# A change to a kernel

A Trainium2 kernel in Tile for eight cores. Each change is traced through the code before it is run; then its result is given, and at the end why.

## The inputs

From the reference program:

~~~python
D_MODEL = 1024
BATCH = 1
SEQ = 256
DEPTH = 4
N_MIXERS = 3
N_A = (DEPTH + 2) // 3
N_B = (DEPTH + 1) // 3
N_C = DEPTH // 3
CONV_WIDTH = 3
RET_HEADS = 4
RET_DK = D_MODEL // RET_HEADS
RET_DV = 2 * RET_DK
RET_VDIM = RET_HEADS * RET_DV
RET_CHUNK = 128
ROPE_BASE = 10000.0
SGU_HALF = 3 * D_MODEL
SGU_GROUPS = 4
SGU_GD = SGU_HALF // SGU_GROUPS
SGU_CHUNK = 128
N_EXPERTS = 16
N_GROUPS = 4
EXPERTS_PER_GROUP = N_EXPERTS // N_GROUPS
TOP_K = 2
D_EXPERT = D_MODEL // 2
PLE_DIM = 256
ALPHA = (2 * DEPTH) ** 0.25
BETA = (8 * DEPTH) ** -0.25
LN_EPS = 1e-5
kernel_name = "hybrid_conv_retention_sgu_moe_deepnorm"
_drawn_inputs = setup_float32
def setup_float32(seed: int = 0) -> dict:
    key = jax.random.key(0)
    ks = jax.random.split(key, 24)
    def nrm(k, shape, scale):
        return jax.random.normal(k, shape, jnp.float32) * scale
    return {
        "x": nrm(ks[0], (BATCH, SEQ, D_MODEL), 1.0),
        "p": nrm(ks[1], (DEPTH, BATCH, SEQ, PLE_DIM), 1.0),
        "a_w_in": nrm(ks[2], (N_A, D_MODEL, 3 * D_MODEL), D_MODEL ** -0.5),
        "a_conv_w": nrm(ks[3], (N_A, CONV_WIDTH, D_MODEL), CONV_WIDTH ** -0.5),
        "a_w_out": nrm(ks[4], (N_A, D_MODEL, D_MODEL), D_MODEL ** -0.5 * BETA),
        "b_w_in": nrm(ks[5], (N_B, D_MODEL, 2 * D_MODEL + 2 * RET_VDIM), D_MODEL ** -0.5),
        "b_w_out": nrm(ks[6], (N_B, RET_VDIM, D_MODEL), RET_VDIM ** -0.5 * BETA),
        "c_w_in": nrm(ks[7], (N_C, D_MODEL, 2 * SGU_HALF), D_MODEL ** -0.5),
        "c_ln_g": 1.0 + nrm(ks[8], (N_C, SGU_HALF), 0.02),
        "c_ln_b": nrm(ks[9], (N_C, SGU_HALF), 0.02),
        "c_w_s": nrm(ks[10], (N_C, SGU_GROUPS, SGU_CHUNK, SGU_CHUNK), 0.5 * SGU_CHUNK ** -0.5),
        "c_b_s": 1.0 + nrm(ks[11], (N_C, SGU_GROUPS, SGU_CHUNK), 0.1),
        "c_w_out": nrm(ks[12], (N_C, SGU_HALF, D_MODEL), SGU_HALF ** -0.5 * BETA),
        "router_w": nrm(ks[13], (D_MODEL, N_EXPERTS), D_MODEL ** -0.5),
        "router_b": nrm(ks[14], (N_EXPERTS,), 0.01),
        "moe_w_gate": nrm(ks[15], (DEPTH, N_EXPERTS, D_MODEL, D_EXPERT), D_MODEL ** -0.5),
        "moe_w_up": nrm(ks[16], (DEPTH, N_EXPERTS, D_MODEL, D_EXPERT), D_MODEL ** -0.5),
        "moe_w_down": nrm(ks[17], (DEPTH, N_EXPERTS, D_EXPERT, D_MODEL), D_EXPERT ** -0.5 * BETA),
        "ln_g": 1.0 + nrm(ks[18], (DEPTH, 2, D_MODEL), 0.02),
        "ln_b": nrm(ks[19], (DEPTH, 2, D_MODEL), 0.02),
        "ple_w_proj": nrm(ks[20], (DEPTH, PLE_DIM, D_MODEL), PLE_DIM ** -0.5),
        "ple_w_gate": nrm(ks[21], (DEPTH, D_MODEL, D_MODEL), D_MODEL ** -0.5),
        "ple_b_gate": nrm(ks[22], (DEPTH, D_MODEL), 0.02),
    }
def setup_float32(seed=0):
    import zlib
    import numpy as np
    out = dict(_drawn_inputs(seed))
    spreads = {}
    factors = {'c_ln_g': 26.394, 'c_ln_b': 22.346, 'ple_b_gate': 3.499}
    for name, (base, spread) in spreads.items():
        noise = np.random.default_rng([zlib.crc32(name.encode()), seed]).standard_normal(out[name].shape)
        drawn = base * np.exp(spread * noise) if base else spread * noise
        out[name] = __import__('jax').numpy.asarray(drawn.astype(out[name].dtype))
    for name, factor in factors.items():
        out[name] = (out[name] * factor).astype(out[name].dtype)
    return out
def setup_inputs():
    return {k: jnp.asarray(v).astype(jnp.bfloat16) for k, v in setup_float32(0).items()}
~~~

## The kernel

This version passes the check below. Parts that the changes do not touch are left out, as marked.

~~~python
import numpy as np
import ml_dtypes
import concourse.bass as bass
from concourse import mybir
BF = mybir.dt.bfloat16
F32 = mybir.dt.float32
HF = mybir.dt.float16
AF = mybir.ActivationFunctionType
ALU = mybir.AluOpType
DEPTH_DMA = 3
NSLOT = 14
PE, DV, AC, AT, X = "PE", "DVE", "ACT", "AT", "X"
XCH = 1.9
G8 = [list(range(8))]
DEPTH = 4
ALPHA = (2 * DEPTH) ** 0.25
EPS = 1e-5
ALL = ("core_a", "core_b", "hbm")
def input_shard_spec():
    return {
        "a_conv_w": (None, None, ALL),
        "a_w_out": (None, ALL, None),
# ... lines 23 to 38 left out
    sel = np.zeros((128, 16), np.float32)
# ... lines 40 to 62 left out
def kernel(tc, ins, outs):
    nc = tc.nc
    out = outs[0]
    V, S, T = nc.vector, nc.scalar, nc.tensor
# ... lines 67 to 73 left out
    apid = nc.scalar.partition_id()
    from contextlib import ExitStack
    with ExitStack() as st:
        cst = st.enter_context(tc.sbuf_pool(name="cst", bufs=1))
        wp = st.enter_context(tc.sbuf_pool(name="wp", bufs=NSLOT))
        act = st.enter_context(tc.sbuf_pool(name="act", bufs=1))
        psum = st.enter_context(tc.psum_pool(name="ps", bufs=4))
        cur = [0]
        def ps(shape, dt=F32, name="ps"):
            return psum.tile(shape, dt, tag=f"ps{cur[0]}", name=name)
        loads = []
        def load(dst, src):
            d = nc.sync.dma_start(out=dst, in_=src)
            depth = DEPTH_DMA + (len(loads) < 40)
            if len(loads) >= depth:
                tc.add_manual_dep(d.ins, loads[-depth].ins.name,
                                  mybir.DependencyInfo(mybir.DependencyClass.Sync, mybir.DependencyReason.DATA),
                                  reason="bound the loads in flight")
            loads.append(d)
        sent = [None]
        def exchange(dst, src, c, kind, **pat):
            with tc.collective(replica_groups=G8, shared_outs=[dst], sems=1, stream=f"{kind}{c}") as cc:
                n = cc.remote_dma_broadcast_einops(dst, src, remote_sem=cc.sems[0], **pat)
                cc.wait_inc(cc.sems[0], n, acquire=[dst])
                if sent[0] is not None:
                    tc.add_manual_dep(cc.last_trigger.ins, sent[0].ins.name,
                                      mybir.DependencyInfo(mybir.DependencyClass.NoSync, mybir.DependencyReason.DATA),
                                      reason="sends in the order written")
                sent[0] = cc.last_trigger
        xr = cst.tile([128, 2, 1024], BF, name="xr")
        nc.scalar.dma_start(out=xr[:], in_=ins["x"][0].rearrange("(c p) d -> p c d", p=128))
        misc = cst.tile([128, 400], BF, name="misc")
        nc.scalar.dma_start(out=misc[:], in_=misc_d[:, :])
        ident, sel, trilm, ones = misc[:, 0:128], misc[:, 128:144], misc[:, 144:272], misc[:, 272:400]
        identh = cst.tile([128, 128], HF, name="identh")
        V.tensor_copy(out=identh[:], in_=ident)
        aident = cst.tile([128, 128], F32, name="aident")
        V.tensor_scalar(out=aident[:], in0=ident, scalar1=ALPHA, scalar2=None, op0=ALU.mult)
        bgr = cst.tile([10, 128], BF, name="bgr")
        nc.scalar.dma_start(out=bgr[0:4, :], in_=ins["ple_b_gate"][:, :])
        nc.scalar.dma_start(out=bgr[4:10, :], in_=ins["a_conv_w"].rearrange("l w c -> (l w) c"))
        def own_residual(c):
            xres[c] = act.tile([128, 8, 16], F32, tag=f"xres{c}", name=f"xres{c}")
            V.tensor_copy(out=xres[c][:], in_=xT[c][:, :, bass.ds(vpid * 16, 16)])
        xT = [None, None]
        xres = [None, None]
        for c in range(2):
            pt = ps([128, 8, 128], BF)
            for k in range(8):
                T.transpose(pt[:, k, :], xr[:, c, k * 128:(k + 1) * 128], ident)
            xT[c] = act.tile([128, 8, 128], HF, tag=f"xT{c}", bufs=2, name=f"xT{c}")
            V.tensor_copy(out=xT[c][:, 0:4], in_=pt[:, 0:4])
            S.copy(out=xT[c][:, 4:8], in_=pt[:, 4:8])
            own_residual(c)
        pt = ps([128, 10], BF)
        T.transpose(pt[:], bgr[:], ident[0:10, 0:10])
        bgT = cst.tile([128, 10], F32, name="bgT")
        V.tensor_copy(out=bgT[:, 4:10], in_=pt[:, 4:10])
        V.tensor_scalar(out=bgT[:, 0:4], in0=pt[:, 0:4], scalar1=0.5, scalar2=None, op0=ALU.mult)
        diag = cst.tile([128, 2, 3, 128], BF, name="diag")
        for sl in range(2):
            for w in range(3):
                V.tensor_scalar(out=diag[:, sl, w, :], in0=ident, scalar1=bgT[:, 4 + sl * 3 + w:5 + sl * 3 + w], scalar2=None, op0=ALU.mult)
        zA = {}
        kqT = [None, None]
        vR = [None, None]
        def evict_half(rows, po, cols, scale):
            if scale:
                yield scale[1]
            yield AC, 0.5
            S.activation(out=rows[:, cols], in_=po[:], func=AF.Copy, scale=scale[0][0][:, 0:1] if scale else 1.0)
        def out_proj(z, wo, nk, c, nm, scale=None):
            po = [ps([128, 512]) for _ in range(2)]
            rows[c] = act.tile([128, 1024], HF, tag=f"rows{c}", name=nm)
            a = None
            for hh in range(2):
                yield PE, 0.265 * nk
                for b in range(nk):
                    T.matmul(po[hh][:], lhsT=z[:, b, :], rhs=wo[:, b, hh * 512:(hh + 1) * 512], start=(b == 0), stop=(b == nk - 1))
                if hh == 0:
                    a = spawn(evict_half(rows[c], po[0], slice(0, 512), scale))
            if scale:
                yield scale[1]
            yield DV, 0.62
            if scale:
                V.tensor_scalar(out=rows[c][:, 512:1024], in0=po[1][:], scalar1=scale[0][0][:, 0:1], scalar2=None, op0=ALU.mult)
            else:
                V.tensor_copy(out=rows[c][:, 512:1024], in_=po[1][:])
            yield a
        def rs_sum(res, c):
            yield X, 0.1
            rv = act.tile([128, 1024], HF, tag=f"rv{c}", name="rv")
            exchange(rv[:], rows[c][:], c, "rs", rearrange="R (S i) f -> S (R i) f")
            yield X, XCH - 0.6
            yield PE, 0.26
            py = ps([128, 8, 16])
            T.matmul(py[:].rearrange("p m i -> p (m i)"), lhsT=aident[:], rhs=res()[:].rearrange("p m i -> p (m i)"), start=True, stop=False)
            yield X, 0.25
            yield PE, 0.21
            for m in range(8):
                T.matmul(py[:, m, :], lhsT=rv[:, m * 128:(m + 1) * 128], rhs=sel, start=False, stop=(m == 7))
            return py
        I32 = mybir.dt.int32
        def rsqrt(v, shape, tag, filler=None, scale=1.0):
            y = act.tile(shape, F32, tag=f"rq{tag}", name="rq")
            a = act.tile(shape, F32, tag=f"ra{tag}", name="rqa")
            e = act.tile(shape, F32, tag=f"re{tag}", name="rqe")
            yield DV, 1.15
            V.tensor_scalar(out=e[:], in0=v, scalar1=0.0, scalar2=EPS / scale, op0=ALU.max, op1=ALU.add)
            if scale != 1.0:
                V.tensor_scalar(out=e[:], in0=e[:], scalar1=scale, scalar2=None, op0=ALU.mult)
            V.tensor_scalar(out=y[:].bitcast(I32), in0=e[:].bitcast(I32), scalar1=1, scalar2=None, op0=ALU.logical_shift_right)
            V.tensor_scalar(out=y[:].bitcast(I32), in0=y[:].bitcast(I32), scalar1=-1, scalar2=0x5F3759DF, op0=ALU.mult, op1=ALU.add)
            for it in range(2):
                if it:
                    yield DV, 0.83 if filler else 0.63
                    if filler:
                        filler()
                V.tensor_tensor(out=a[:], in0=y[:], in1=y[:], op=ALU.mult)
                V.scalar_tensor_tensor(out=a[:], in0=a[:], scalar=-0.5, in1=e[:], op0=ALU.mult, op1=ALU.mult)
                V.scalar_tensor_tensor(out=y[:], in0=a[:], scalar=1.5, in1=y[:], op0=ALU.add, op1=ALU.mult)
            return y
        def square(y2, py):
            yield AC, 0.2
            S.activation(out=y2[:], in_=py[:], func=AF.Square)
        def add_beta(h, y, bb):
            yield DV, 0.2
            V.tensor_tensor(out=h[:], in0=y[:], in1=bb, op=ALU.add)
        def layer_norm(py, l, w, c):
            o = l * 16 + w * 8
            gb = K["lnT"][:, o:o + 8].unsqueeze(2).to_broadcast([128, 8, 16])
            bb = K["lnT"][:, 64 + o:64 + o + 8].unsqueeze(2).to_broadcast([128, 8, 16])
            y1 = act.tile([128, 8, 16], HF, tag=f"y1{c}", name="y1")
            y2 = act.tile([128, 8, 16], BF, tag=f"y2{c}", name="y2")
            a = spawn(square(y2, py))
            yield DV, 0.2
            V.tensor_copy(out=y1[:], in_=py[:])
            yield a
            yield PE, 0.43
            pst = ps([128, 2, 16])
            for q, yq in enumerate((y1, y2)):
                for m in range(8):
                    T.matmul(pst[:, q, :], lhsT=ones, rhs=yq[:, m, :], start=(m == 0), stop=(m == 7))
            yield DV, 0.75
            m, e2 = pst[:, 0, :], pst[:, 1, :]
            v = act.tile([128, 16], F32, tag=f"lv{c}", name="lv")
            m_ = act.tile([128, 16], F32, tag=f"lm{c}", name="lm")
            y = act.tile([128, 8, 16], F32, tag=f"y{c}", name="y")
            V.tensor_copy(out=m_[:], in_=m)
            V.tensor_tensor(out=v[:], in0=m_[:], in1=m_[:], op=ALU.mult)
            V.tensor_tensor(out=y[:], in0=py[:], in1=m_[:].unsqueeze(1).to_broadcast([128, 8, 16]), op=ALU.subtract)
            V.tensor_tensor(out=v[:], in0=e2, in1=v[:], op=ALU.subtract)
            rq = yield from rsqrt(v[:], [128, 16], c, filler=lambda: V.tensor_tensor(out=y[:], in0=y[:], in1=gb, op=ALU.mult))
            yield DV, 0.62
            V.tensor_tensor(out=y[:], in0=y[:], in1=rq[:].unsqueeze(1).to_broadcast([128, 8, 16]), op=ALU.mult)
            h16 = act.tile([128, 8, 16], HF, tag=f"h16{c}", name="h16")
            V.tensor_tensor(out=h16[:], in0=y[:], in1=bb, op=ALU.add)
            h = act.tile([128, 8, 16], F32, tag=f"h{c}{w}", name="h")
            return h, h16, spawn(add_beta(h, y, bb))
        def gather_T(h16, c):
            t = act.tile([128, 8, 8, 16], HF, tag=f"hT{c}", name=f"hT{c}")
            exchange(t[:].rearrange("p r k i -> p r (k i)"), h16[:].rearrange("p k i -> p (k i)"), c, "h", repeat="R p f -> S p R f")
            return t
        def mixer_a(l, c):
            yield from need(("win", l))
            yield PE, 1.1
            win, wo = W["win", l], W["wo", l]
            pg = ps([128, 3, 128])
            def gate(g):
                for k in range(8):
                    T.matmul(pg[:, g, :], lhsT=win[:, k, g, :], rhs=xT[c][:, k, :], start=(k == 0), stop=(k == 7))
            def late_gate():
                yield PE, 0.53
                gate(0)
            gate(1)
            gate(2)
            lg = spawn(late_gate())
            if c == 0:
                zA[l] = act.tile([128, 258], HF, tag="zA", name="zA")
                nc.gpsimd.memset(zA[l][:, 0:2], 0.0)
            z, b0, sl = zA[l], c * 128, l // 3
            cc_ = act.tile([128, 128], F32, tag=f"cgate{c}", name="cgate")
# ... lines 256 to 260 left out
            gate0 = act.tile([128, 128], F32, tag=f"ct{c}", name="ct")
            def gate_copy():
                yield lg
                yield AC, 0.2
                S.copy(out=gate0[:], in_=pg[:, 0, :])
# ... lines 266 to 272 left out
            zg = act.tile([128, 1, 128], HF, tag=f"zg{c}", name="zg")
            V.tensor_tensor(out=zg[:, 0, :], in0=pc[:], in1=gate0[:], op=ALU.mult)
            yield from out_proj(zg, wo[:].unsqueeze(1), 1, c, "rowsA")
        B = {}
        def b_consts():
            B["rope"] = cst.tile([128, 2, 2, 192], F32, name="rope")
            nc.sync.dma_start(out=B["rope"][:], in_=rope_d[bass.ds(spid % 2, 1)].rearrange("o p c a n -> (o p) c a n"))
            B["dec"] = cst.tile([128, 2, 64], F32, name="dec")
            nc.sync.dma_start(out=B["dec"][:], in_=dec_d[bass.ds(spid, 1)].rearrange("o p a n -> (o p) a n"))
            B["j"] = vpid % 2
            for c in range(2):
                B["zT", c] = cst.tile([128, 4, 128], HF, name=f"zTb{c}")
                nc.gpsimd.memset(B["zT", c][:], 0.0)
                B["sq", c] = cst.tile([128, 4, 128], BF, name=f"sqb{c}")
                nc.gpsimd.memset(B["sq", c][:], 0.0)
        def mixer_b(l, c):
# ... lines 289 to 299 left out
            sg = act.tile([128, 4, 64], F32, tag=f"fa{c}", name="sg")
            def values():
# ... lines 302 to 306 left out
                vR[c] = act.tile([128, 512], HF, tag=f"vR{c}", name="vR")
                vm = act.tile([128, 2], F32, tag=f"vm{c}", name="vm")
# ... lines 309 to 314 left out
            def gates():
                yield from need(("g", l))
                yield PE, 1.05
                pg = ps([128, 4, 64])
                for b in range(4):
                    for k in range(8):
                        T.matmul(pg[:, b, :], lhsT=wg[:, k, b * 128:(b + 1) * 128], rhs=xq[k], start=(k == 0), stop=(k == 7))
                yield AC, 0.4
                S.activation(out=sg[:], in_=pg[:], func=AF.Silu)
# ... lines 324 to 326 left out
            ra = act.tile([128, 2, 192], F32, tag="ra", name="ra")
            rb_ = act.tile([128, 2, 192], F32, tag="rbb", name="rbb")
# ... lines 329 to 331 left out
            kq = act.tile([128, 2, 192], HF, tag=f"kq{c}", name="kq")
# ... lines 333 to 338 left out
            for s in range(c + 1):
                for b in range(2):
                    T.matmul(pscore[:, s, :], lhsT=kqT[s][:, b, 0:128], rhs=kq[:, b, 128:192], start=(b == 0), stop=(b == 1))
            sgs = spawn(gates())
            yield DV, 0.33
            sm = act.tile([128, 2, 64], HF, tag=f"sm{c}", name="sm")
            V.tensor_tensor(out=sm[:, 0:c + 1, :], in0=pscore[:, 0:c + 1, :], in1=B["dec"][:, 1 - c:2, :], op=ALU.mult)
            yield sv
            mark(l)
            yield PE, 0.27 * (c + 1)
            po_ = ps([128, 4, 64])
            for b in range(4):
                for s in range(c + 1):
                    T.matmul(po_[:, b, :], lhsT=vR[s][:, b * 128:(b + 1) * 128], rhs=sm[:, s, :], start=(s == 0), stop=(s == c))
            rq = [None]
            def spread():
                yield AC, 0.4
                sq = B["sq", c]
                S.activation(out=sq[:, :, bass.ds((apid % 2) * 64, 64)], in_=po_[:], func=AF.Square)
                yield PE, 0.1
                pvar = ps([128, 1])
                for b in range(4):
                    T.matmul(pvar[:], lhsT=sq[:, b, :], rhs=ones[:, 0:1], start=(b == 0), stop=(b == 3))
                rq[0] = yield from rsqrt(pvar[:], [128, 1], f"b{c}", scale=2.0)
            yield sgs
            yield DV, 0.4
            zT = B["zT", c]
            V.tensor_tensor(out=zT[:, :, bass.ds(j * 64, 64)], in0=po_[:], in1=sg[:], op=ALU.mult)
            sp = spawn(spread())
            yield from need(("wo", l))
            yield from out_proj(zT, wo, 4, c, "rowsB", (rq, sp))
        C = {}
        def c_consts():
            ws = cst.tile([128, 128], BF, name="ws")
            nc.sync.dma_start(out=ws[:], in_=ins["c_w_s"][0, 0])
            C["bs"] = cst.tile([1, 128], BF, name="cbs")
            nc.sync.dma_start(out=C["bs"][:], in_=ins["c_b_s"][0])
            for nm in ("c_ln_g", "c_ln_b"):
                C[nm] = cst.tile([128, 384], BF, name=nm + "_t")
                nc.sync.dma_start(out=C[nm][:], in_=ins[nm][0].partition_broadcast(128))
            C["one"] = cst.tile([1, 128], BF, name="one")
            nc.gpsimd.memset(C["one"][:], 1.0)
            yield AT, 70.0
            yield PE, 0.1
            pt = ps([128, 128], BF)
            T.transpose(pt[:], ws[:], ident)
            yield DV, 0.3
            C["ws"] = cst.tile([128, 128], BF, name="wsT")
            V.tensor_tensor(out=C["ws"][:], in0=pt[:], in1=trilm, op=ALU.mult)
        def mixer_c(l, c):
# ... lines 389 to 396 left out
            u = act.tile([128, 3, 128], F32, tag=f"fb{c}", name="cu32")
            def first_half():
                yield from need(("u", l))
                yield PE, 1.6
                pu = ps([128, 3, 128])
                for b in range(3):
                    for k in range(8):
                        T.matmul(pu[:, b, :], lhsT=wu[:, k, b * 128:(b + 1) * 128], rhs=xk[:, k, :], start=(k == 0), stop=(k == 7))
                yield AC, 0.5
                S.activation(out=u[:], in_=pu[:], func=AF.Gelu)
            yield AC, 1.7
            v = act.tile([128, 384], HF, tag=f"fa{c}", name="cv16")
            S.activation(out=v[:], in_=pv[:], func=AF.Gelu)
            su = spawn(first_half())
            yield DV, 1.1
            bs = act.tile([128, 6], F32, tag=f"cbs{c}", name="cbst")
            V.bn_stats(out=bs[:], in_=v[:])
            mv = act.tile([128, 2], F32, tag=f"cmv{c}", name="cmv")
# ... lines 415 to 417 left out
            sa = act.tile([128, 8, 2], F32, tag=f"csa{c}", name="csa")
            exchange(sa[:], mv[:], c, "s", repeat="R p f -> S p R f")
            vg = act.tile([128, 384], HF, tag=f"cvn{c}", name="cvg")
            def by_gain():
                yield DV, 0.5
                V.tensor_tensor(out=vg[:], in0=v[:], in1=C["c_ln_g"][:], op=ALU.mult)
            sg = spawn(by_gain())
            yield X, XCH - 0.6
            yield DV, 0.6
            s2 = act.tile([128, 4], F32, tag=f"cs2{c}", name="cs2")
            V.tensor_reduce(out=s2[:, 0:2], in_=sa[:].rearrange("p r f -> p f r"), axis=mybir.AxisListType.X, op=ALU.add)
            V.scalar_tensor_tensor(out=s2[:, 2:3], in0=s2[:, 0:1], scalar=0.125, in1=s2[:, 0:1], op0=ALU.mult, op1=ALU.mult)
            V.tensor_tensor(out=s2[:, 3:4], in0=s2[:, 1:2], in1=s2[:, 2:3], op=ALU.subtract)
            rq = yield from rsqrt(s2[:, 3:4], [128, 1], f"s{c}", scale=0.125)
            yield DV, 0.5
            wr = act.tile([128, 2, 128], HF, tag=f"wr{c}", name="wr")
            V.tensor_scalar(out=wr[:, 0, :], in0=C["ws"][:], scalar1=rq[:, 0:1], scalar2=None, op0=ALU.mult)
            V.tensor_scalar(out=wr[:, 1, :], in0=wr[:, 0, :], scalar1=s2[:, 0:1], scalar2=-0.125, op0=ALU.mult, op1=ALU.mult)
            yield su
            yield sg
            yield PE, 0.8
            pvs = ps([128, 3, 128])
            for b in range(3):
                cols = slice(b * 128, (b + 1) * 128)
                T.matmul(pvs[:, b, :], lhsT=C["c_ln_b"][:, cols], rhs=C["ws"][:], start=True, stop=False)
                T.matmul(pvs[:, b, :], lhsT=C["one"][:], rhs=C["bs"][:], start=False, stop=False)
                T.matmul(pvs[:, b, :], lhsT=vg[:, cols], rhs=wr[:, 0, :], start=False, stop=False)
                T.matmul(pvs[:, b, :], lhsT=C["c_ln_g"][:, cols], rhs=wr[:, 1, :], start=False, stop=True)
            yield DV, 0.6
            zT = act.tile([128, 3, 128], HF, tag=f"mhe{c}", bufs=2, name="czT")
            V.tensor_tensor(out=zT[:], in0=pvs[:], in1=u[:], op=ALU.mult)
            yield from need(("wo", l))
            yield from out_proj(zT, wo, 3, c, "rowsC")
        def router(h, l, c):
            yield PE, 0.27
            pl = ps([16, 16])
            for m in range(8):
                T.matmul(pl[:], lhsT=h[:, m, :], rhs=K["rw32"][:, m, :], start=(m == 0), stop=(m == 7))
            a = lambda n, w=16: act.tile([16, w], F32, tag=f"r{n}{c}", name=f"r{n}")
# ... lines 457 to 463 left out
            hl = act.tile([16, 2, 4, 2], F32, tag=f"rhl{c}", name="rhl")
# ... lines 465 to 467 left out
            q4 = act.tile([16, 4, 4], F32, tag=f"rq4{c}", name="rq4")
# ... lines 469 to 485 left out
            wms[c] = act.tile([128, 2], F32, tag=f"wm{c}", name="wm")
            exchange(wms[c][:], w2[:], c, "w", rearrange="R p (S e) -> S (R p) e")
            yield X, XCH - 0.7
        def by_tanh(l, c):
            return l == 2 or (l == 1 and c == 1)
        def ffn_gate(sg, p_, tanh):
            yield AC, 0.62
            if not tanh:
                S.activation(out=sg[:], in_=p_[:], func=AF.Silu)
                return
            S.activation(out=sg[:], in_=p_[:], func=AF.Tanh, scale=0.5)
            yield DV, 0.65
            V.scalar_tensor_tensor(out=sg[:], in0=sg[:], scalar=1.0, in1=p_[:], op0=ALU.add, op1=ALU.mult)
        def ffn_mul(he, sg, p_, after):
            yield after
            yield DV, 0.65
            V.tensor_tensor(out=he[:], in0=p_[:], in1=sg[:], op=ALU.mult)
        def ffn_scale(tmp, po, wm, routed):
            yield routed
            yield AC, 0.6
            S.activation(out=tmp, in_=po[:], func=AF.Copy, scale=wms[wm][:, 0:1])
        def ffn_add(row, po, tmp, wm, after):
            yield after
            yield DV, 0.7
            V.scalar_tensor_tensor(out=row, in0=po[:], scalar=wms[wm][:, 1:2], in1=tmp, op0=ALU.mult, op1=ALU.add)
        def moe(l, c, routed):
            hT, hes, muls = hTs[c], [], []
            for e in range(2):
                pp = []
                for i in range(2):
                    yield from need(("moe", l, 3 * e + i))
                    for b in range(4):
                        yield PE, 0.53
                        if b == 0:
                            pp.append(ps([128, 4, 128]))
                        for k in range(8):
                            T.matmul(pp[i][:, b, :], lhsT=W["moe", l, 3 * e + i][:, k, b * 128:(b + 1) * 128], rhs=hT[:, :, k, :], start=(k == 0), stop=(k == 7))
                    if c == 1:
                        fin_stage(("moe", l, 3 * e + i))
                    if i == 0:
                        sg = act.tile([128, 4, 128], HF, tag=f"msg{c}", name="msg")
                        ga = spawn(ffn_gate(sg, pp[0], by_tanh(l, c)))
                he = act.tile([128, 4, 128], HF, tag=f"mhe{c}", bufs=2, name="mhe")
                hes.append(he)
                muls.append(spawn(ffn_mul(he, sg, pp[1], ga)))
            tmp = act.tile([128, 1024], HF, tag=f"mtmp{c}", name="mtmp")
            rows[c] = act.tile([128, 1024], HF, tag=f"rows{c}", name="rowsM")
            scaled = [None, None]
            for e in range(2):
                yield muls[e]
                yield from need(("moe", l, 3 * e + 2))
                for hh in range(2):
                    yield PE, 1.05
                    po = ps([128, 512])
                    cols = slice(hh * 512, (hh + 1) * 512)
                    for b in range(4):
                        T.matmul(po[:], lhsT=hes[e][:, b, :], rhs=W["moe", l, 3 * e + 2][:, b, cols], start=(b == 0), stop=(b == 3))
                    if e == 0:
                        scaled[hh] = spawn(ffn_scale(tmp[:, cols], po, c, routed))
                    else:
                        last = spawn(ffn_add(rows[c][:, cols], po, tmp[:, cols], c, scaled[hh]))
                if c == 1:
                    fin_stage(("moe", l, 3 * e + 2))
            yield last
        embs = {}
        def embed(l):
            yield from need(("pr", l))
            yield PE, 0.3
            pr = W["pr", l]
            pt = ps([128, 2, 2, 128], BF)
            for k in range(2):
                for c in range(2):
                    T.transpose(pt[:, k, c, :], pr[:, c, k * 128:(k + 1) * 128], ident)
            pT = act.tile([128, 2, 256], BF, tag="pT", name="pT")
            yield AC, 0.5
            S.copy(out=pT[:], in_=pt[:].rearrange("p k c t -> p k (c t)"))
            yield PE, 0.3
            pe_ = ps([128, 256])
            for k in range(2):
                T.matmul(pe_[:], lhsT=K["wpj"][:, l, k, :], rhs=pT[:, k, :], start=(k == 0), stop=(k == 1))
            embs[l] = act.tile([128, 256], F32, tag="emb", bufs=2, name="emb")
            yield AC, 0.3
            S.activation(out=embs[l][:], in_=pe_[:], func=AF.Copy, scale=0.5)
        def residual(ga, h, c):
            yield X, XCH - 0.7
            yield h[1]
            yield DV, 0.2
            xres[c] = act.tile([128, 8, 16], F32, tag=f"xres{c}", name="xres")
            V.tensor_tensor(out=xres[c][:], in0=ga[:], in1=h[0][:], op=ALU.add)
        def ple(hT, h, l, c):
# ... lines 576 to 582 left out
            g = act.tile([128, 128], F32, tag=f"pg{c}", name="pg")
# ... lines 584 to 588 left out
            x16 = act.tile([128, 8, 16], HF, tag=f"x16{c}", name="x16")
# ... lines 590 to 592 left out
        K = {}
        lnr = cst.tile([128, 128], BF, name="lnr")
        nc.gpsimd.dma_start(out=lnr[0:64, :], in_=ins["ln_g"].rearrange("l w (m p) -> (l w m) p", p=128))
        nc.gpsimd.dma_start(out=lnr[64:128, :], in_=ins["ln_b"].rearrange("l w (m p) -> (l w m) p", p=128))
        wpj = cst.tile([128, DEPTH, 2, 128], BF, name="wpj")
        nc.gpsimd.dma_start(out=wpj[:], in_=ins["ple_w_proj"].rearrange("l (k p) n -> p l k n", p=128))
        K["wpj"] = wpj
        rw = cst.tile([128, 8, 16], BF, name="rw")
        nc.gpsimd.dma_start(out=rw[:], in_=ins["router_w"].rearrange("(k p) e -> p k e", p=128))
        rb = cst.tile([16, 16], BF, name="rb")
        nc.gpsimd.dma_start(out=rb[:], in_=ins["router_b"][:].partition_broadcast(16))
        def late_consts():
            yield AT, 17.0
            yield PE, 0.1
            pt = ps([128, 128], BF)
            T.transpose(pt[:], lnr[:], ident)
            yield DV, 0.6
            lnT = cst.tile([128, 128], F32, name="lnT")
            V.tensor_copy(out=lnT[:], in_=pt[:])
            rw32 = cst.tile([128, 8, 16], F32, name="rw32")
            V.tensor_copy(out=rw32[:], in_=rw[:])
            rb32 = cst.tile([16, 16], F32, name="rb32")
            V.tensor_copy(out=rb32[:], in_=rb[:])
            K.update(lnT=lnT, rw32=rw32, rb32=rb32)
        items = []
        def add(key, stage, shape, pieces):
            items.append((key, stage, shape, pieces))
        def kp(ap):
            return ap.rearrange("(k p) n -> p k n", p=128)
        def whole(src, n):
            q = 4 if n % 4 == 0 else n
            return [(lambda t, a=a: t[:, a:a + n // q], src[:, a:a + n // q]) for a in range(0, n, n // q)]
        hd = spid // 2
        for l in range(DEPTH):
            if l % 3 == 0:
                src = ins["a_w_in"][l // 3].rearrange("(k p) (g n) -> p k g n", p=128, g=3)
                add(("win", l), ("mix", l), [128, 8, 3, 128],
                    [(lambda t, g=g: t[:, :, g, :], src[:, :, g, bass.ds(spid * 128, 128)]) for g in (1, 2, 0)])
                add(("wo", l), ("mix", l), [128, 1024], [(lambda t: t[:], ins["a_w_out"][l // 3])])
            elif l == 1:
                wi = kp(ins["b_w_in"][0])
# ... lines 634 to 653 left out
        for key, stage, shape, pieces in items:
# ... lines 655 to 659 left out
        def feed():
            while nxt[0] < len(items):
                i = nxt[0]
                key, stage, shape, pieces = items[i]
                if i >= NSLOT and items[i - NSLOT][1] not in done:
                    return
                t = wp.tile(shape, BF, tag="w", name="w")
                for f, src in pieces:
                    load(f(t), src)
                W[key] = t
                nxt[0] += 1
        rows, hTs, wms, emb_of = [None] * 2, [None] * 2, [None] * 2, {}
        MIX = {0: mixer_a, 1: mixer_b, 2: mixer_c}
        def feed():
            while nxt[0] < len(items):
                key, stage, shape, pieces = items[nxt[0]]
                if stage is None:
                    if key[1] >= 2 and ("ple", key[1] - 2) not in done:
                        return
                    t = act.tile(shape, BF, tag=key[0], bufs=2, name=key[0])
                else:
# ... lines 681 to 683 left out
                    t = wp.tile(shape, BF, tag="w", name="w")
# ... lines 685 to 688 left out
        def need(key):
            while key not in W:
                yield X, 0.3
            yield AT, arrive[key]
        def mark(l):
            mixed[l].end, mixed[l].over = clock[0], True
        def fin_stage(*keys):
            done.update(keys)
            feed()
        z_of = {}
        def program(c):
            for l in range(DEPTH):
# ... lines 701 to 713 left out
                def route(h=h, hd_=hd_):
                    yield hd_
                    yield from router(h, l, c)
# ... lines 717 to 722 left out
                py = yield from rs_sum(lambda: h, c)
                h2, h216, h2d = yield from layer_norm(py, l, 1, c)
                yield X, 0.1
                h2T = gather_T(h216, c)
                yield X, XCH - 0.4
                g, x16 = yield from ple(h2T, h2, l, c)
                yield X, 0.1
                if l < 3:
                    xT[c] = act.tile([128, 8, 128], HF, tag=f"xT{c}", bufs=2, name=f"xT{c}")
                    exchange(xT[c][:], x16, c, "x", repeat="R p f -> S p R f")
                    ga = act.tile([128, 8, 16], F32, tag=f"ga{c}", name="ga")
                    exchange(ga[:], g[:], c, "g", rearrange="R p (S i) -> S p R i")
                    res_of[c] = spawn(residual(ga, (h2, h2d), c))
                    yield X, XCH - 0.4
                    yield res_of[c]
                    continue
                yield PE, 0.1
                pt = ps([128, 128], HF)
                T.transpose(pt[:], x16, identh[:])
                yield DV, 0.33
                xo = act.tile([128, 128], BF, tag=f"xo{c}", name="xo")
                V.tensor_copy(out=xo[:], in_=pt[:])
                yield X, 0.1
                fin = act.tile([128, 8, 128], BF, tag=f"rv{c}", name="fin")
                exchange(fin[:], xo[:], c, "x", repeat="R p f -> S p R f")
                nc.sync.dma_start(out=out[0, c * 128:(c + 1) * 128, :], in_=fin[:].rearrange("p r n -> p (r n)"))
        class Task:
            def __init__(self, gen, prio, c, ready):
                self.gen, self.prio, self.c, self.ready = gen, prio, c, ready
                self.over, self.end, self.want, self.on, self.last, self.age = False, 0.0, None, None, None, 0
        tasks, free, clock, LAT = [], {PE: 0.0, DV: 0.0, AC: 0.0}, [12.0], 0.13
        now_prio, res_of, loads_seen = [0], [None, None], []
        def spawn(gen, prio=0):
            t = Task(gen, prio or now_prio[0], cur[0], clock[0])
            t.age = len(loads_seen)
            loads_seen.append(0)
            tasks.append(t)
            advance(t)
            return t
        def advance(t):
            while True:
                saved = cur[0], now_prio[0], clock[0]
                cur[0], now_prio[0], clock[0] = t.c, t.prio, t.ready
# ... lines 766 to 828 left out
~~~

## The check

Each version is built for the chip and then run in the instruction-level simulator with its race detector on. The run must end, and the outputs must be finite and agree with the reference within bounds. A version can fail by a data race, a semaphore race, a deadlock, NaN or inf, wrong values, a read of memory that it has not written, or a refusal by the build. The simulator fills memory that was never written with NaN and refuses most reads of bytes that still belong to an earlier tile. Tile gives a tile its slot at its first write; tiles of one tag take their slots in the order in which the code first writes them, while other ready work may be reordered; a deadlock over slots is found when the kernel is built.

## Change 1, to the kernel above

~~~diff
--- before.py
+++ after.py
@@ -109,6 +109,13 @@
         V.tensor_copy(out=identh[:], in_=ident)
         aident = cst.tile([128, 128], F32, name="aident")
         V.tensor_scalar(out=aident[:], in0=ident, scalar1=ALPHA, scalar2=None, op0=ALU.mult)
+        amean = cst.tile([128, 128], F32, name="amean")
+        V.tensor_scalar(out=amean[:], in0=ones, scalar1=-ALPHA, scalar2=None, op0=ALU.mult)
+        selm = cst.tile([128, 8, 16], HF, name="selm")
+        V.tensor_scalar(out=selm[:], in0=sel.unsqueeze(1).to_broadcast([128, 8, 16]), scalar1=-1.0 / 1024, scalar2=None, op0=ALU.mult)
+        epsr = cst.tile([1, 144], F32, name="epsr")
+        nc.gpsimd.memset(epsr[:, 0:128], 1.0)
+        nc.gpsimd.memset(epsr[:, 128:144], EPS)
         bgr = cst.tile([10, 128], BF, name="bgr")
         nc.scalar.dma_start(out=bgr[0:4, :], in_=ins["ple_b_gate"][:, :])
         nc.scalar.dma_start(out=bgr[4:10, :], in_=ins["a_conv_w"].rearrange("l w c -> (l w) c"))
@@ -137,61 +144,59 @@
         zA = {}
         kqT = [None, None]
         vR = [None, None]
-        def evict_half(rows, po, cols, scale):
+        def evict_half(rows, po, scale):
             if scale:
                 yield scale[1]
             yield AC, 0.5
-            S.activation(out=rows[:, cols], in_=po[:], func=AF.Copy, scale=scale[0][0][:, 0:1] if scale else 1.0)
+            S.activation(out=rows[:, 0:512], in_=po[:], func=AF.Copy, scale=scale[0][0][:, 0:1] if scale else 1.0, accum_out=rows[:, 1024:1025])
         def out_proj(z, wo, nk, c, nm, scale=None):
             po = [ps([128, 512]) for _ in range(2)]
-            rows[c] = act.tile([128, 1024], HF, tag=f"rows{c}", name=nm)
+            rows[c] = act.tile([128, 1026], HF, tag=f"rows{c}", name=nm)
             a = None
             for hh in range(2):
                 yield PE, 0.265 * nk
                 for b in range(nk):
                     T.matmul(po[hh][:], lhsT=z[:, b, :], rhs=wo[:, b, hh * 512:(hh + 1) * 512], start=(b == 0), stop=(b == nk - 1))
                 if hh == 0:
-                    a = spawn(evict_half(rows[c], po[0], slice(0, 512), scale))
+                    a = spawn(evict_half(rows[c], po[0], scale))
             if scale:
                 yield scale[1]
-            yield DV, 0.62
-            if scale:
-                V.tensor_scalar(out=rows[c][:, 512:1024], in0=po[1][:], scalar1=scale[0][0][:, 0:1], scalar2=None, op0=ALU.mult)
-            else:
-                V.tensor_copy(out=rows[c][:, 512:1024], in_=po[1][:])
+            yield DV, 0.72
+            V.tensor_scalar(out=rows[c][:, 512:1024], in0=po[1][:], scalar1=scale[0][0][:, 0:1] if scale else 1.0, scalar2=0.0,
+                            op0=ALU.mult, op1=ALU.add, accum_out=rows[c][:, 1025:1026])
             yield a
         def rs_sum(res, c):
             yield X, 0.1
-            rv = act.tile([128, 1024], HF, tag=f"rv{c}", name="rv")
+            rv = act.tile([128, 1026], HF, tag=f"rv{c}", name="rv")
             exchange(rv[:], rows[c][:], c, "rs", rearrange="R (S i) f -> S (R i) f")
-            yield X, XCH - 0.6
-            yield PE, 0.26
+            yield X, XCH - 1.4
+            yield DV, 0.25
+            rsum = act.tile([128, 16], F32, tag=f"rsum{c}", name="rsum")
+            V.tensor_reduce(out=rsum[:], in_=res()[:].rearrange("p m i -> p i m"), axis=mybir.AxisListType.X, op=ALU.add)
+            yield PE, 0.5
             py = ps([128, 8, 16])
             T.matmul(py[:].rearrange("p m i -> p (m i)"), lhsT=aident[:], rhs=res()[:].rearrange("p m i -> p (m i)"), start=True, stop=False)
+            T.matmul(py[:], lhsT=amean[:], rhs=rsum[:].unsqueeze(1).to_broadcast([128, 8, 16]), start=False, stop=False)
             yield X, 0.25
-            yield PE, 0.21
+            yield PE, 0.31
+            for q in range(2):
+                T.matmul(py[:], lhsT=rv[:, 1024 + q:1025 + q].to_broadcast([128, 128]), rhs=selm[:], start=False, stop=False)
             for m in range(8):
                 T.matmul(py[:, m, :], lhsT=rv[:, m * 128:(m + 1) * 128], rhs=sel, start=False, stop=(m == 7))
             return py
         I32 = mybir.dt.int32
-        def rsqrt(v, shape, tag, filler=None, scale=1.0):
-            y = act.tile(shape, F32, tag=f"rq{tag}", name="rq")
-            a = act.tile(shape, F32, tag=f"ra{tag}", name="rqa")
-            e = act.tile(shape, F32, tag=f"re{tag}", name="rqe")
-            yield DV, 1.15
-            V.tensor_scalar(out=e[:], in0=v, scalar1=0.0, scalar2=EPS / scale, op0=ALU.max, op1=ALU.add)
-            if scale != 1.0:
-                V.tensor_scalar(out=e[:], in0=e[:], scalar1=scale, scalar2=None, op0=ALU.mult)
-            V.tensor_scalar(out=y[:].bitcast(I32), in0=e[:].bitcast(I32), scalar1=1, scalar2=None, op0=ALU.logical_shift_right)
-            V.tensor_scalar(out=y[:].bitcast(I32), in0=y[:].bitcast(I32), scalar1=-1, scalar2=0x5F3759DF, op0=ALU.mult, op1=ALU.add)
-            for it in range(2):
-                if it:
-                    yield DV, 0.83 if filler else 0.63
-                    if filler:
-                        filler()
-                V.tensor_tensor(out=a[:], in0=y[:], in1=y[:], op=ALU.mult)
-                V.scalar_tensor_tensor(out=a[:], in0=a[:], scalar=-0.5, in1=e[:], op0=ALU.mult, op1=ALU.mult)
-                V.scalar_tensor_tensor(out=y[:], in0=a[:], scalar=1.5, in1=y[:], op0=ALU.add, op1=ALU.mult)
+        MAGIC = 0x5F3759DF
+        def guess(y, e, halved):
+            V.tensor_scalar(out=y[:].bitcast(I32), in0=e.bitcast(I32), scalar1=-0.5, scalar2=float(MAGIC - (0x800000 if halved else 0)),
+                            op0=ALU.mult, op1=ALU.add)
+        def rsqrt_rows(e, tag):
+            y = act.tile([128, 1], F32, tag=f"rq{tag}", name="rq")
+            t = act.tile([128, 1], F32, tag=f"ra{tag}", name="rqa")
+            yield DV, 1.05
+            guess(y, e, False)
+            for step in (-3.0, -12.0):
+                V.scalar_tensor_tensor(out=t[:], in0=y[:], scalar=e, in1=y[:], op0=ALU.mult, op1=ALU.mult)
+                V.scalar_tensor_tensor(out=y[:], in0=t[:], scalar=step, in1=y[:], op0=ALU.add, op1=ALU.mult)
             return y
         def square(y2, py):
             yield AC, 0.2
@@ -203,29 +208,30 @@
             o = l * 16 + w * 8
             gb = K["lnT"][:, o:o + 8].unsqueeze(2).to_broadcast([128, 8, 16])
             bb = K["lnT"][:, 64 + o:64 + o + 8].unsqueeze(2).to_broadcast([128, 8, 16])
-            y1 = act.tile([128, 8, 16], HF, tag=f"y1{c}", name="y1")
             y2 = act.tile([128, 8, 16], BF, tag=f"y2{c}", name="y2")
+            y = act.tile([128, 8, 16], F32, tag=f"y{c}", name="y")
             a = spawn(square(y2, py))
+            yield PE, 0.05
+            var = ps([128, 16])
+            T.matmul(var[:], lhsT=epsr[:, 0:128], rhs=epsr[:, 128:144], start=True, stop=False)
             yield DV, 0.2
-            V.tensor_copy(out=y1[:], in_=py[:])
+            V.tensor_tensor(out=y[:], in0=py[:], in1=gb, op=ALU.mult)
             yield a
-            yield PE, 0.43
-            pst = ps([128, 2, 16])
-            for q, yq in enumerate((y1, y2)):
-                for m in range(8):
-                    T.matmul(pst[:, q, :], lhsT=ones, rhs=yq[:, m, :], start=(m == 0), stop=(m == 7))
-            yield DV, 0.75
-            m, e2 = pst[:, 0, :], pst[:, 1, :]
-            v = act.tile([128, 16], F32, tag=f"lv{c}", name="lv")
-            m_ = act.tile([128, 16], F32, tag=f"lm{c}", name="lm")
-            y = act.tile([128, 8, 16], F32, tag=f"y{c}", name="y")
-            V.tensor_copy(out=m_[:], in_=m)
-            V.tensor_tensor(out=v[:], in0=m_[:], in1=m_[:], op=ALU.mult)
-            V.tensor_tensor(out=y[:], in0=py[:], in1=m_[:].unsqueeze(1).to_broadcast([128, 8, 16]), op=ALU.subtract)
-            V.tensor_tensor(out=v[:], in0=e2, in1=v[:], op=ALU.subtract)
-            rq = yield from rsqrt(v[:], [128, 16], c, filler=lambda: V.tensor_tensor(out=y[:], in0=y[:], in1=gb, op=ALU.mult))
+            yield PE, 0.22
+            for m in range(8):
+                T.matmul(var[:], lhsT=ones, rhs=y2[:, m, :], start=False, stop=(m == 7))
+            n = lambda q: act.tile([128, 16], F32, tag=f"l{q}{c}", name=f"l{q}")
+            hf, sq, t = n("h"), n("s"), n("t")
+            yield DV, 1.4
+            guess(hf, var[:], True)
+            V.scalar_tensor_tensor(out=sq[:], in0=hf[:], scalar=2.0, in1=var[:], op0=ALU.mult, op1=ALU.mult)
+            V.tensor_tensor(out=t[:], in0=sq[:], in1=hf[:], op=ALU.mult)
+            V.scalar_tensor_tensor(out=hf[:], in0=t[:], scalar=-1.5, in1=hf[:], op0=ALU.add, op1=ALU.mult)
+            V.scalar_tensor_tensor(out=sq[:], in0=t[:], scalar=-1.5, in1=sq[:], op0=ALU.add, op1=ALU.mult)
+            V.tensor_tensor(out=t[:], in0=sq[:], in1=hf[:], op=ALU.mult)
+            V.scalar_tensor_tensor(out=hf[:], in0=t[:], scalar=-1.5, in1=hf[:], op0=ALU.add, op1=ALU.mult)
             yield DV, 0.62
-            V.tensor_tensor(out=y[:], in0=y[:], in1=rq[:].unsqueeze(1).to_broadcast([128, 8, 16]), op=ALU.mult)
+            V.tensor_tensor(out=y[:], in0=y[:], in1=hf[:].unsqueeze(1).to_broadcast([128, 8, 16]), op=ALU.mult)
             h16 = act.tile([128, 8, 16], HF, tag=f"h16{c}", name="h16")
             V.tensor_tensor(out=h16[:], in0=y[:], in1=bb, op=ALU.add)
             h = act.tile([128, 8, 16], F32, tag=f"h{c}{w}", name="h")
@@ -359,7 +365,10 @@
                 pvar = ps([128, 1])
                 for b in range(4):
                     T.matmul(pvar[:], lhsT=sq[:, b, :], rhs=ones[:, 0:1], start=(b == 0), stop=(b == 3))
-                rq[0] = yield from rsqrt(pvar[:], [128, 1], f"b{c}", scale=2.0)
+                e = act.tile([128, 1], F32, tag=f"be{c}", name="be")
+                yield DV, 0.2
+                V.tensor_scalar(out=e[:], in0=pvar[:], scalar1=512.0, scalar2=256 * EPS, op0=ALU.mult, op1=ALU.add)
+                rq[0] = yield from rsqrt_rows(e[:, 0:1], f"b{c}")
             yield sgs
             yield DV, 0.4
             zT = B["zT", c]
@@ -428,10 +437,11 @@
             V.tensor_reduce(out=s2[:, 0:2], in_=sa[:].rearrange("p r f -> p f r"), axis=mybir.AxisListType.X, op=ALU.add)
             V.scalar_tensor_tensor(out=s2[:, 2:3], in0=s2[:, 0:1], scalar=0.125, in1=s2[:, 0:1], op0=ALU.mult, op1=ALU.mult)
             V.tensor_tensor(out=s2[:, 3:4], in0=s2[:, 1:2], in1=s2[:, 2:3], op=ALU.subtract)
-            rq = yield from rsqrt(s2[:, 3:4], [128, 1], f"s{c}", scale=0.125)
+            V.tensor_scalar(out=s2[:, 3:4], in0=s2[:, 3:4], scalar1=0.0, scalar2=8 * EPS, op0=ALU.max, op1=ALU.add)
+            rq = yield from rsqrt_rows(s2[:, 3:4], f"s{c}")
             yield DV, 0.5
             wr = act.tile([128, 2, 128], HF, tag=f"wr{c}", name="wr")
-            V.tensor_scalar(out=wr[:, 0, :], in0=C["ws"][:], scalar1=rq[:, 0:1], scalar2=None, op0=ALU.mult)
+            V.tensor_scalar(out=wr[:, 0, :], in0=C["ws"][:], scalar1=rq[:, 0:1], scalar2=8 ** 0.5 / 16, op0=ALU.mult, op1=ALU.mult)
             V.tensor_scalar(out=wr[:, 1, :], in0=wr[:, 0, :], scalar1=s2[:, 0:1], scalar2=-0.125, op0=ALU.mult, op1=ALU.mult)
             yield su
             yield sg
@@ -504,10 +514,10 @@
             yield routed
             yield AC, 0.6
             S.activation(out=tmp, in_=po[:], func=AF.Copy, scale=wms[wm][:, 0:1])
-        def ffn_add(row, po, tmp, wm, after):
+        def ffn_add(row, total, po, tmp, wm, after):
             yield after
-            yield DV, 0.7
-            V.scalar_tensor_tensor(out=row, in0=po[:], scalar=wms[wm][:, 1:2], in1=tmp, op0=ALU.mult, op1=ALU.add)
+            yield DV, 0.75
+            V.scalar_tensor_tensor(out=row, in0=po[:], scalar=wms[wm][:, 1:2], in1=tmp, op0=ALU.mult, op1=ALU.add, accum_out=total)
         def moe(l, c, routed):
             hT, hes, muls = hTs[c], [], []
             for e in range(2):
@@ -529,7 +539,7 @@
                 hes.append(he)
                 muls.append(spawn(ffn_mul(he, sg, pp[1], ga)))
             tmp = act.tile([128, 1024], HF, tag=f"mtmp{c}", name="mtmp")
-            rows[c] = act.tile([128, 1024], HF, tag=f"rows{c}", name="rowsM")
+            rows[c] = act.tile([128, 1026], HF, tag=f"rows{c}", name="rowsM")
             scaled = [None, None]
             for e in range(2):
                 yield muls[e]
@@ -543,7 +553,7 @@
                     if e == 0:
                         scaled[hh] = spawn(ffn_scale(tmp[:, cols], po, c, routed))
                     else:
-                        last = spawn(ffn_add(rows[c][:, cols], po, tmp[:, cols], c, scaled[hh]))
+                        last = spawn(ffn_add(rows[c][:, cols], rows[c][:, 1024 + hh:1025 + hh], po, tmp[:, cols], c, scaled[hh]))
                 if c == 1:
                     fin_stage(("moe", l, 3 * e + 2))
             yield last
@@ -608,7 +618,8 @@
             T.transpose(pt[:], lnr[:], ident)
             yield DV, 0.6
             lnT = cst.tile([128, 128], F32, name="lnT")
-            V.tensor_copy(out=lnT[:], in_=pt[:])
+            V.tensor_scalar(out=lnT[:, 0:64], in0=pt[:, 0:64], scalar1=2.0, scalar2=None, op0=ALU.mult)
+            V.tensor_copy(out=lnT[:, 64:128], in_=pt[:, 64:128])
             rw32 = cst.tile([128, 8, 16], F32, name="rw32")
             V.tensor_copy(out=rw32[:], in_=rw[:])
             rb32 = cst.tile([16, 16], F32, name="rb32")
@@ -743,7 +754,7 @@
                 xo = act.tile([128, 128], BF, tag=f"xo{c}", name="xo")
                 V.tensor_copy(out=xo[:], in_=pt[:])
                 yield X, 0.1
-                fin = act.tile([128, 8, 128], BF, tag=f"rv{c}", name="fin")
+                fin = act.tile([128, 8, 128], BF, tag=f"mtmp{c}", name="fin")
                 exchange(fin[:], xo[:], c, "x", repeat="R p f -> S p R f")
                 nc.sync.dma_start(out=out[0, c * 128:(c + 1) * 128, :], in_=fin[:].rearrange("p r n -> p (r n)"))
         class Task:
~~~

### Trace

1. Hunks in order.
- Constants: `amean` [128,128] F32, `selm` [128,8,16] HF, `epsr` [1,144] F32.
- `evict_half`/`out_proj`: rows become [128,1026] HF, with accumulator outputs in columns 1024 and 1025.
- `rs_sum`: `rv` is 1026 wide, there is a new `rsum` tile, and three extra matmuls go into `py`.
- `rsqrt` is replaced by `guess` and `rsqrt_rows`.
- `layer_norm`: `var` replaces `pst`, `y1` and the mean are gone, and the new tags are `lh`, `ls`, `lt`.
- `mixer_b`: new tile `be`. `mixer_c`: floor on `s2[:, 3:4]` and a factor on `wr`.
- `ffn_add`/`moe`: accumulator outputs, rows 1026 wide.
- `late_consts`: gain doubled. `fin` moves from tag `rv` to `mtmp`.

2. Value of `ones`. The old code used `pst[:, 0, :]` directly as the mean over 8 blocks of 128 partitions, so an element must be 1/1024. The old `pvar` with `scale=2.0` agrees: 512 columns, 2/1024 = 1/512. Hence `amean` = -ALPHA/1024.

3. Does `py` come out centred? `rsum[p,i]` is the sum over m of the residual. The `amean` matmul sums it over 128 partitions and gives -ALPHA times the residual mean at every (m,i), which matches the `aident` term. For the branch, `lhsT=rv[:, 1024 + q:1025 + q].to_broadcast([128, 128])` and `selm` = -sel/1024 give -(sum over R of total q)/1024 for token i. q=0 covers columns 0:512 and q=1 covers 512:1024. The sum over R runs over the same eight partial rows that the main matmuls sum through `sel`. Centred.

4. Flags on `py`. The `aident` matmul with `start=True` covers all 128 columns; `amean`, both q trips and m=0..7 use `start=False`. As the Trainium skill's PSUM page states, such matmuls add where the written bit is set, and it is set on all 128 columns. The output is 512 bytes, inside one bank. F32 pairs with F32, HF with HF, and HF with BF as before.

5. Who writes rows 1024 and 1025 before the send? In `out_proj`, ACT writes 1024 in the same instruction as 0:512, and DVE writes 1025 with 512:1024; `yield a` stands before the generator ends, and `exchange` is traced afterwards. In `moe`, e=1 hh=0 writes 1024 and hh=1 writes 1025, each in the instruction that writes its half row. All 1026 columns have a writer. The send `R (S i) f` takes 16 rows of 2052 bytes per destination, with f=1026 on both sides. The two totals are adjacent 2-byte elements in SBUF, where element alignment is enough; the whole-word rule belongs to PSUM.

6. Are the accumulator outputs legal in HF? ACT and DVE compute in fp32, and the sum is rounded once on output. In `V.tensor_scalar`, `scalar2=0.0` with `op1=ALU.add` leaves the value unchanged and makes the accumulation an add. The Trainium skill does not say that a 2-byte accumulator output is refused. Whether the builder's low-precision check covers it is not visible; a possible guard may sit in lines 67 to 73. This remains a risk, not a fault. Numerically, an fp16 rounding of a total near 30 is about 0.01, and divided by 1024 about 1e-5 in the mean: harmless.

7. The guess. `-0.5 * int + MAGIC` for e=1.0: -532676608 + 1597463007 = 1064786399 = 0x3F7759DF, about 0.97. The fp32 ALU loses some low bits above 2^24, irrelevant to a seed. With `halved`, subtracting 0x800000 lowers the exponent by one, so `hf` = y/2. Reading `var` as int32 from PSUM is a 4-byte aligned read.

8. Newton steps in `layer_norm`. sq = 2·(y/2)·e = y·e. t = sq·hf = e·y²/2. hf = (t-1.5)·hf = -y'/2. sq = (t-1.5)·sq = -e·y'. t = e·y'²/2, positive. hf = (t-1.5)·(-y'/2) = +y''/2. Is the missing factor 2 supplied? `lnT[:, 0:64]` is scaled by 2.0, and `gb` uses `o:o + 8` with o at most 3·16+8 = 56, so it stays under 64; `bb` starts at 64 and is unscaled. The result is right. Each instruction has at most one PSUM tensor input (`var`, or `py`).

9. Is `var` mean square plus EPS? The K=1 matmul gives 1.0·EPS with `start=True` on 16 columns; eight `ones` matmuls then add. `yield a` holds them until `square` has been traced, so y2 has a writer. The variance is a sum of squares, so the lost `max` with 0 is not needed. `epsr` has both ranges 0:128 and 128:144 memset by GpSimd in SBUF.

10. `rsqrt_rows`. After step -3: y = -2y'. t = 4e·y'². After step -12: (t-12)(-2y') = 8y'(3-e·y'²) = 16y''. In `mixer_b`, e = 512·pvar + 256·EPS = 256(2·pvar+EPS), so 16/sqrt(e) = 1/sqrt(2·pvar+EPS), the old value. Partitions with zero squares give e = 0.00256: finite. In `mixer_c`, e = v + 8·EPS; the old result was sqrt(8)/sqrt(e), and `8 ** 0.5 / 16` restores it. `wr[:, 1, :]` derives from the corrected `wr[:, 0, :]`.

11. PSUM slots. `ps{c}` has 4 slots. After `moe`, the order po(e1,h0), po(e1,h1), py, var reuses the slot of po(e0,h1) or something later, whose reader `ffn_scale` is before `ffn_add` in the chain. `var` replaces `pst` one for one, merely earlier, and needs no reader of `py` to free it. `py` is last read earlier than before. No cycle appears; `advance` is left out.

12. `res()` is now called after 0.5 instead of 1.3. Is h written by then? In the second sum, h comes from `add_beta`; `route` yields `hd_`, and the moe rows need `wms` through `routed`, so h is traced long before. For layers after the first, `yield res_of[c]` precedes the next layer. The first sum's argument is in left-out lines of `program`.

13. `fin` in `mtmp{c}`: 2048 bytes, like `tmp`. Could a peer write while `tmp` is still read? A peer's last `xo` needs this core's `h216`, which follows its `rs` receive, itself after every core sent rows, after `ffn_add` read `tmp`. The data chain orders it, in addition to `shared_outs` and the tag. `rv` now keeps one shape.

14. Tags and space. `rsum{c}` could coincide with a router tag `r{n}{c}` in left-out lines; both would be short-lived. Growth is 512+256+576 bytes plus small tiles, minus `y1`: small. Whether a left-out line still calls `rsqrt` cannot be seen; every printed call is replaced.

15. Weighing. Algebra, shapes, writers and slots all close. The riskiest new access is the 2-byte accumulator total in rows 1024:1026, closed for writing by `accum_out=rows[c][:, 1025:1026]` beside `yield a`; its acceptance by a builder check is the leftover doubt (H), ahead of a slot problem in unseen scheduling. The forecast is a pass.

Verdict before the run: it passes the check (chance of passing: 80 in 100).

### Result

The version was refused by the build.

~~~text
ValueError: Not accumulating in float32! This might be a precision bug. Fix or silence `with nc.allow_low_precision(reason=...):`
~~~

## Trying a fix

Step 6 left this as a risk: `float32` in the message is what the HF accumulator outputs of `evict_half`, `out_proj` and `ffn_add` are not. All three get F32 totals, each then copied into its HF column by its own engine, so the exchange stays as written.

~~~diff
--- before.py
+++ after.py
@@ -145,12 +145,14 @@
         kqT = [None, None]
         vR = [None, None]
-        def evict_half(rows, po, scale):
+        def evict_half(rows, tot, po, scale):
             if scale:
                 yield scale[1]
             yield AC, 0.5
-            S.activation(out=rows[:, 0:512], in_=po[:], func=AF.Copy, scale=scale[0][0][:, 0:1] if scale else 1.0, accum_out=rows[:, 1024:1025])
+            S.activation(out=rows[:, 0:512], in_=po[:], func=AF.Copy, scale=scale[0][0][:, 0:1] if scale else 1.0, accum_out=tot[:, 0:1])
+            S.copy(out=rows[:, 1024:1025], in_=tot[:, 0:1])
         def out_proj(z, wo, nk, c, nm, scale=None):
             po = [ps([128, 512]) for _ in range(2)]
             rows[c] = act.tile([128, 1026], HF, tag=f"rows{c}", name=nm)
+            tot = act.tile([128, 2], F32, tag=f"btot{c}", name="btot")
             a = None
             for hh in range(2):
@@ -159,10 +161,11 @@
                     T.matmul(po[hh][:], lhsT=z[:, b, :], rhs=wo[:, b, hh * 512:(hh + 1) * 512], start=(b == 0), stop=(b == nk - 1))
                 if hh == 0:
-                    a = spawn(evict_half(rows[c], po[0], scale))
+                    a = spawn(evict_half(rows[c], tot, po[0], scale))
             if scale:
                 yield scale[1]
             yield DV, 0.72
             V.tensor_scalar(out=rows[c][:, 512:1024], in0=po[1][:], scalar1=scale[0][0][:, 0:1] if scale else 1.0, scalar2=0.0,
-                            op0=ALU.mult, op1=ALU.add, accum_out=rows[c][:, 1025:1026])
+                            op0=ALU.mult, op1=ALU.add, accum_out=tot[:, 1:2])
+            V.tensor_copy(out=rows[c][:, 1025:1026], in_=tot[:, 1:2])
             yield a
         def rs_sum(res, c):
@@ -515,8 +518,9 @@
             yield AC, 0.6
             S.activation(out=tmp, in_=po[:], func=AF.Copy, scale=wms[wm][:, 0:1])
-        def ffn_add(row, total, po, tmp, wm, after):
+        def ffn_add(row, col, total, po, tmp, wm, after):
             yield after
             yield DV, 0.75
             V.scalar_tensor_tensor(out=row, in0=po[:], scalar=wms[wm][:, 1:2], in1=tmp, op0=ALU.mult, op1=ALU.add, accum_out=total)
+            V.tensor_copy(out=col, in_=total)
         def moe(l, c, routed):
             hT, hes, muls = hTs[c], [], []
@@ -541,4 +545,5 @@
             tmp = act.tile([128, 1024], HF, tag=f"mtmp{c}", name="mtmp")
             rows[c] = act.tile([128, 1026], HF, tag=f"rows{c}", name="rowsM")
+            tot = act.tile([128, 2], F32, tag=f"btot{c}", name="btot")
             scaled = [None, None]
             for e in range(2):
@@ -554,5 +559,5 @@
                         scaled[hh] = spawn(ffn_scale(tmp[:, cols], po, c, routed))
                     else:
-                        last = spawn(ffn_add(rows[c][:, cols], rows[c][:, 1024 + hh:1025 + hh], po, tmp[:, cols], c, scaled[hh]))
+                        last = spawn(ffn_add(rows[c][:, cols], rows[c][:, 1024 + hh:1025 + hh], tot[:, hh:hh + 1], po, tmp[:, cols], c, scaled[hh]))
                 if c == 1:
                     fin_stage(("moe", l, 3 * e + 2))
~~~

All three accumulator outputs are now F32, and the copies into the HF columns only cast. Each copy follows its total on the same engine, so `yield a` and the tasks still cover all 1026 columns. The new tag `btot{c}` takes 8 bytes of data per core half, and the branch and `moe` tiles take turns in it. A second fault may lie behind the refusal, as nothing after it was checked, perhaps in `guess` or the broadcast `lhsT`. Chance of passing: 74 in 100.

The patched version passed the check.

The run confirms that F32 totals and the slots satisfy the build and that the values and races pass in the simulator; the patched version was not run on a chip. The patch cures the fault for the check: each sum now lands in F32 and is rounded by an explicit copy. It keeps the whole change and gives up only the direct write of the totals, for one small copy per half row. The totals that the exchange sends are still fp16: the rounding that step 6 called harmless stays, and now comes after the F32 sum. The 8 bytes of `btot{c}` are per partition and for each chunk `c` of 128 tokens, not per half of a core. No hunk was tested alone.

## Why change 1 failed

The ground is the message: this builder requires an accumulation of change 1 to end in float32 unless `nc.allow_low_precision` silences the check, and it judges the dtype of the output, not the size of the rounding. Before change 1 no printed line had an `accum_out`, and the one printed `tensor_reduce` wrote the F32 tile `s2`. The added `V.tensor_reduce` into `rsum` is F32 too. Which HF total is traced first is not shown; likely one in `out_proj`, since layer 0's mixer precedes its `moe`.

On a chip. The build refuses this version, so no program exists and nothing reaches a chip.

The trace in hindsight. Step 6 reached the exact place and left it open: "Whether the builder's low-precision check covers it is not visible; a possible guard may sit in lines 67 to 73. This remains a risk, not a fault." It allowed that an unseen line might already grant permission, and it argued from numerical harmlessness, which a dtype check does not weigh.

The printed text gave better evidence. The section on the check counts "a refusal by the build" as a failure. The passing kernel shows no 2-byte accumulator output, so its passing was no evidence of a permission, and the diff adds none. Step 15 then ranked this (H) as the leading doubt yet forecast a pass.

Step 12's "0.5 instead of 1.3" is right, since `XCH` is 1.9. Step 10's "e = 0.00256" is also right.

To carry over. When a change adds an accumulated sum, such as an `accum_out`, read the dtype of the tile that receives it: a sum that does not accumulate in float32 can be refused by this builder unless `nc.allow_low_precision` is in force, however harmless the rounding is. Accumulate into float32 and cast with a copy.
